# A change to a kernel

A Trainium2 kernel in Tile. Each change is traced through the code before it is run; then its result is given, and at the end why.

## The inputs

From the reference program:

~~~python
D_MODEL = 1024
BATCH = 1
SEQ = 1024
DEPTH = 2
CTX_LEN = 256
GRID_W = 64
CHUNK = 64
EPS = 1e-6
MLSTM_HEAD_DIM = 128
MLSTM_WIDTH = D_MODEL // 2
MLSTM_HEADS = MLSTM_WIDTH // MLSTM_HEAD_DIM
S5_WIDTH = D_MODEL - MLSTM_WIDTH
S5_GROUP = 16
S5_GROUPS = S5_WIDTH // S5_GROUP
S5_STATE = 64
GDN_HEAD_DIM = 128
GDN_WIDTH = D_MODEL
GDN_HEADS = GDN_WIDTH // GDN_HEAD_DIM
FFN_HIDDEN = ((8 * D_MODEL + 3 * 256 - 1) // (3 * 256)) * 256
EVEN_IN = 4 * MLSTM_WIDTH + 4 * MLSTM_HEADS + S5_WIDTH
ODD_IN = 4 * GDN_WIDTH + 4 * GDN_HEADS
kernel_name = "hybrid_mlstm_s5_gdn_prefix_dit"
~~~

The reference program's inputs, by name, type and shape:

~~~text
x: float32 [1, 1024, 1024]
c: float32 [1, 1024]
ctx: float32 [1, 256, 1024]
c_ctx: float32 [1024]
ada_w: float32 [2, 1024, 6144]
ada_b: float32 [2, 6144]
norm1_w: float32 [2, 1024]
norm2_w: float32 [2, 1024]
ffn_w1: float32 [2, 1024, 2816]
ffn_w3: float32 [2, 1024, 2816]
ffn_w2: float32 [2, 2816, 1024]
final_norm_w: float32 [1024]
ev_w_in: float32 [1, 1024, 2576]
ev_i_bias: float32 [1, 2, 4]
ev_f_bias: float32 [1, 2, 4]
ev_head_norm_w: float32 [1, 512]
ev_lam_re: float32 [1, 2, 32, 64]
ev_lam_im: float32 [1, 2, 32, 64]
ev_log_dt: float32 [1, 2, 32]
ev_b_re: float32 [1, 2, 32, 64, 16]
ev_b_im: float32 [1, 2, 32, 64, 16]
ev_c_re: float32 [1, 2, 32, 16, 64]
ev_c_im: float32 [1, 2, 32, 16, 64]
ev_d: float32 [1, 512]
ev_w_glu: float32 [1, 512, 1024]
ev_w_out: float32 [1, 1024, 1024]
od_w_in: float32 [1, 1024, 4128]
od_conv_w: float32 [1, 3, 3, 1, 3072]
od_a_log: float32 [1, 2, 8]
od_dt_bias: float32 [1, 2, 8]
od_head_norm_w: float32 [1, 1024]
od_w_out: float32 [1, 1024, 1024]
~~~

## The kernel

This version passes the check below. Parts that the changes do not touch are left out, as marked.

~~~python
from contextlib import ExitStack
import concourse.bass as bass
import concourse.tile as tile
from concourse import mybir
F32 = mybir.dt.float32
F32R = mybir.dt.float32r
BF16 = mybir.dt.bfloat16
I32 = mybir.dt.int32
AF = mybir.ActivationFunctionType
ALU = mybir.AluOpType
AX = mybir.AxisListType
PSUM = bass.MemoryType.PSUM
DRAM = bass.MemoryType.DRAM
P = 128
D = 1024
KB = D // P
NCTX = 256
NLAT = 1024
T = NCTX + NLAT
NCH = T // P
CHUNKS = [(0, 256), (256, 512), (768, 512)]
EPS = 1e-6
BIG = -1.0e30
# ... lines 24 to 30 stand in the diff
F3, F4 = 18, 12
G1, G2, G3 = 2, 2, 14
N1, N2, N3, M2 = 40, 45, 68, 12
W1, W2, NI, NJ, NP, NK, NQ, NR = 1, 2, 2, 2, 4, 2, 10, 8
self_end = object()
class Kernel:
    def __init__(self, tc, ins, out, dumps=None, stop=None):
        self.tc = tc
        self.nc = tc.nc
        self.ins = ins
        self.out = out
        self.dumps = dumps or {}
        self.stop = stop
    def dump(self, name, ap):
        if name in self.dumps:
            self.nc.sync.dma_start(out=self.dumps[name], in_=ap)
    def pool(self, name, bufs=1, space=None, st=None, other=False):
        if other:
            self.tc.swap_default_side()
            try:
                return self.pool(name, bufs, space, st)
            finally:
                self.tc.swap_default_side()
        kw = {} if space is None else {"space": space}
        if space is not DRAM:
            kw["reuse_waits"] = "tile"
        return (st or self.ctx).enter_context(self.tc.tile_pool(name=name, bufs=bufs, **kw))
    def open_banks(self, d, m, c=0):
        self.banks.close()
        self.psd = self.pool("psd", d, PSUM, st=self.banks)
        self.psm = self.pool("psm", m, PSUM, st=self.banks)
        self.psc = self.pool("psc", c, PSUM, st=self.banks) if c else None
    def tri(self, out, fill_keep, fill_else, base, chan, step, op):
        nc = self.nc
        nc.gpsimd.memset(out, fill_keep)
        nc.gpsimd.affine_select(out=out, in_=out, pattern=[[step, out.shape[-1]]], compare_op=op,
                                fill=fill_else, base=base, channel_multiplier=chan)
    def constants(self):
        nc, c = self.nc, self.const
        self.ident = c.tile([P, P], F32, name="ident")
        self.tri(self.ident, 0.0, 1.0, 0, 1, -1, ALU.not_equal)
        self.ones = c.tile([P, P], F32, name="ones")
        nc.vector.memset(self.ones, 1.0)
    def rsqrt(self, out, v, pool, shape, iters=3):
        nc = self.nc
        t = pool.tile(shape, I32, name="rs_i")
        nc.vector.tensor_scalar(out=t, in0=v.bitcast(I32), scalar1=1, scalar2=None,
                                op0=ALU.logical_shift_right)
        nc.vector.tensor_scalar(out=out.bitcast(I32), in0=t, scalar1=-1.0, scalar2=float(0x5F3759DF),
                                op0=ALU.mult, op1=ALU.add)
        a = pool.tile(shape, F32, name="rs_a")
        for _ in range(iters):
            nc.vector.tensor_tensor(out=a, in0=out, in1=out, op=ALU.mult)
            nc.vector.scalar_tensor_tensor(out=a, in0=a, scalar=-0.5, in1=v, op0=ALU.mult, op1=ALU.mult)
            nc.vector.scalar_tensor_tensor(out=out, in0=a, scalar=1.5, in1=out, op0=ALU.add, op1=ALU.mult)
    def load_w(self, w, r0, kb, cols, n=P, pool=None, place=None):
        nc = self.nc
        cols = cols if isinstance(cols, tuple) else (cols,)
        m = n * len(cols)
        raw = self.wraw.tile([P, KB * P], F32, name="w_raw")[:, :kb * m].rearrange("p (k n) -> p k n", n=m)
        for j, c in enumerate(cols):
            nc.sync.dma_start(out=raw[:, :, j * n:(j + 1) * n], in_=w[r0:r0 + kb * P, c:c + n].rearrange("(k p) n -> p k n", p=P))
        pool = pool or self.wsp
        place = place or [pool.tile([P, KB * P], F32R, name=f"w_{p}") for p in ("hi", "lo")]
        hi, lo = (t[:, :kb * m].rearrange("p (k n) -> p k n", n=m) for t in place)
        nc.scalar.copy(out=hi, in_=raw)
        self.w_lo_engine.tensor_tensor(out=lo, in0=raw, in1=hi.bitcast(F32), op=ALU.subtract)
        return hi, lo
    def mm3(self, ps, lhs, rhs, first, last):
        (lh, ll), (rh, rl) = lhs, rhs
        mm = self.nc.tensor.matmul
        mm(ps, lh, rh, start=first, stop=False)
        mm(ps, lh, rl, start=False, stop=False)
        mm(ps, ll, rh, start=False, stop=last)
# ... lines 105 to 111 stand in the diff
    def cond_vectors(self, cp):
        nc, ins = self.nc, self.ins
        rows = cp.tile([16, P], F32, name="c_rows")
        nc.sync.dma_start(out=rows[0:8], in_=ins["c"].rearrange("b (k p) -> (b k) p", p=P))
        nc.sync.dma_start(out=rows[8:16], in_=ins["c_ctx"].rearrange("(k p) -> k p", p=P))
        th = cp.tile([16, P], F32, name="c_th")
        nc.scalar.activation(out=th, in_=rows, func=AF.Tanh, scale=0.5)
        nc.vector.scalar_tensor_tensor(out=th, in0=th, scalar=1.0, in1=rows, op0=ALU.add, op1=ALU.mult)
        ps = self.psm.tile([P, 512], F32, name="c_ps", tag="pm")
        nc.tensor.transpose(ps[:, :16], th, self.ident[:16, :16])
        self.svec = self.const.tile([P, KB, 32], F32, name="svec")
        nc.vector.memset(self.svec, 0.0)
        nc.vector.tensor_scalar(out=self.svec[:, :, 0:2], in0=ps[:, :16].rearrange("p (v k) -> p k v", v=2),
                                scalar1=0.5, scalar2=None, op0=ALU.mult)
        self.mod = self.const.tile([P, 2, 48, 2], F32, name="mod")
        self.amod = self.const.tile([P, 2, 2, KB, 2], F32, name="amod")
    def cond_columns(self, cp):
        nc, ins = self.nc, self.ins
        self.adab = self.const.tile([P, 2, 48], F32, name="adab")
        for i in range(2):
            br = cp.tile([48, P], F32, name=f"b_rows{i}")
            nc.sync.dma_start(out=br, in_=ins["ada_b"][i].rearrange("(k p) -> k p", p=P))
            pb = self.psm.tile([P, 512], F32, name="b_ps", tag="pm")
            nc.tensor.transpose(pb[:, :48], br, self.ident[:48, :48])
            nc.vector.tensor_copy(self.adab[:, i], pb[:, :48])
        nr = cp.tile([64, P], F32, name="n_rows")
        nc.sync.dma_start(out=nr[0:16], in_=ins["norm1_w"].rearrange("i (k p) -> (i k) p", p=P))
        nc.sync.dma_start(out=nr[16:32], in_=ins["norm2_w"].rearrange("i (k p) -> (i k) p", p=P))
        nc.sync.dma_start(out=nr[32:36], in_=ins["ev_head_norm_w"].rearrange("i (k p) -> (i k) p", p=P))
        nc.sync.dma_start(out=nr[36:40], in_=ins["ev_d"].rearrange("i (k p) -> (i k) p", p=P))
        nc.sync.dma_start(out=nr[40:48], in_=ins["od_head_norm_w"].rearrange("i (k p) -> (i k) p", p=P))
        pn = self.psm.tile([P, 512], F32, name="n_ps", tag="pm")
        nc.tensor.transpose(pn[:, :48], nr[:48], self.ident[:48, :48])
        self.ncols = self.const.tile([P, 48], F32, name="ncols")
        nc.vector.tensor_copy(self.ncols, pn[:, :48])
        self.hnw = self.const.tile([P, 4], F32, name="hnw")
        nc.vector.tensor_scalar(out=self.hnw, in0=self.ncols[:, 32:36], scalar1=0.5, scalar2=None, op0=ALU.mult)
    def cond_steps(self, i, m):
        nc = self.nc
        w = self.ins["ada_w"][i]
        ps = self.psm.tile([P, 512], F32, name="a_ps", tag="pm")
        for k in range(KB):
            raw = self.araw.tile([P, D], F32, name="a_raw", tag="a_raw")
            self.last_load = nc.sync.dma_start(out=raw, in_=w[k * P:(k + 1) * P, m * D:(m + 1) * D]).ins
# ... lines 156 to 178 left out
    def norm_rstd(self, ssum_cols, n, scale=1.0 / D):
# ... lines 180 to 190 left out
    def norm_feed(self, key, b, x, first=0, last=KB - 1):
# ... lines 192 to 201 left out
        if b == last:
# ... lines 203 to 211 left out
    def acts(self, ci):
        n = CHUNKS[ci][1]
        pool = self.hy2 if ci == 2 else self.hy
        return tuple(pool.tile([P, KB, n], F32R, name=f"h{p}{ci}") for p in "hl")
    def norm_part(self, i, s, ci, o, n, hs, rstd=None):
# ... lines 217 to 229 left out
        last = None
        for b in range(KB):
# ... lines 232 to 235 left out
            if last is not None:
                low(b - 1, last)
            last = tmp
            yield
        low(KB - 1, last)
    side = iter(())
    def pull(self, n=1):
        for _ in range(n):
            if next(self.side, self_end) is self_end:
                return
    def set_side(self, pieces):
        for _ in self.side:
            pass
# ... lines 249 to 265 left out
    def load_x(self, hs):
# ... lines 267 to 269 left out
        junk = hs[2][1].rearrange("p k t -> p (k t)")[:, :D]
        for ci, (t0, n) in enumerate(CHUNKS):
# ... lines 272 to 275 left out
            for j in range(n // P):
                raw = self.araw.tile([P, D], F32, name="x_raw", tag="a_raw")
# ... lines 278 to 293 left out
    def even_consts(self):
        nc, c = self.nc, self.const
        self.cum = []
        for r in range(2):
            m = c.tile([P, P], F32, name=f"cum{r}")
            nc.gpsimd.memset(m, 1.0)
            nc.gpsimd.affine_select(out=m, in_=m, pattern=[[1 - 2 * r, P]], compare_op=ALU.is_ge,
                                    fill=0.0, base=0, channel_multiplier=2 * r - 1)
# ... lines 302 to 305 left out
        for r in range(2):
            f = self.small.tile([P, P], F32, name="mk_f")
            nc.gpsimd.memset(f, 0.0)
            nc.gpsimd.affine_select(out=f, in_=f, pattern=[[1 - 2 * r, P]], compare_op=ALU.is_ge,
                                    fill=BIG, base=0, channel_multiplier=2 * r - 1)
# ... lines 311 to 313 left out
    def even_select(self, c):
        nc = self.nc
        self.sel = c.tile([P, 8, P], BF16, name="g_sel")
        for r in range(2):
            for h in range(4):
                f = self.small.tile([P, P], F32, name="mk_f")
                nc.gpsimd.memset(f, 0.0)
                for b in range(2):
                    nc.gpsimd.affine_select(out=f, in_=f, pattern=[[0, P]], compare_op=ALU.not_equal, fill=1.0,
                                            base=-(64 * b + 32 * r + h), channel_multiplier=1)
                nc.gpsimd.tensor_copy(self.sel[:, r * 4 + h], f)
    def onehot(self, out, row):
        nc = self.nc
        nc.gpsimd.memset(out, 0.0)
        nc.gpsimd.affine_select(out=out, in_=out, pattern=[[0, out.shape[-1]]], compare_op=ALU.not_equal,
                                fill=1.0, base=-row, channel_multiplier=1)
# ... lines 330 to 358 left out
        for ci, (t0, n) in enumerate(CHUNKS):
# ... lines 360 to 362 left out
    def mlstm_gates(self, gk):
# ... lines 364 to 396 left out
        bp = gp.tile([P, NCH, 2, 32], F32, name="g_bp")
        lp = gp.tile([P, NCH, 2, 32], F32, name="g_lp")
        nc.vector.memset(bp, 0.0)
        nc.vector.memset(lp, 0.0)
        for r in range(2):
            nc.vector.tensor_copy(bp[:, :, r, 0:4], bcol[:, r])
# ... lines 403 to 410 left out
        for c0 in range(0, NCH, 4):
            k = min(4, NCH - c0)
            pt = self.psm.tile([P, 512], F32, name="g_pt", tag="pm")
            for c in range(k):
                nc.tensor.transpose(pt[:64, c * P:(c + 1) * P], bp[:, c0 + c].rearrange("p r x -> p (r x)"), self.ident)
# ... lines 416 to 477 left out
    def mlstm_load(self, h, t, dp, wp):
# ... lines 479 to 483 left out
        with self.tc.issue_after(self.last_load):
            load("kT", 1, dp)
            load("qT", 0, dp)
            load("so", 3, dp)
    def mlstm_states(self, h, t, dp, wp):
        nc = self.nc
        kT, vT = t["kT"], t["vT"]
# ... lines 491 to 493 left out
        for c0, k in ((0, 4), (6, 4), (4, 2)):
            pt = self.psd.tile([P, 512], F32, name="k_pt", tag="pd")
            for c in range(k):
                nc.tensor.transpose(pt[:, c * P:(c + 1) * P], kT[:, (c0 + c) * P:(c0 + c + 1) * P], self.ident)
# ... lines 498 to 518 left out
    def mlstm_weights(self, g, t, u, sp):
# ... lines 520 to 522 left out
        for c in range(k):
            sl = slice((c0 + c) * P, (c0 + c + 1) * P)
            nc.tensor.matmul(pst[:, c * P:(c + 1) * P], t["kT"][:, sl], t["qT"][:, sl], start=True, stop=True)
# ... lines 526 to 592 left out
    def mlstm_outputs(self, dp, wp, sp):
        ts = [{} for _ in range(4)]
        us = [{} for _ in self.GROUPS]
# ... lines 596 to 623 left out
    def take(gen, n):
        for _ in range(n):
            if next(gen, self_end) is self_end:
                return
            yield
    def emit(self, *streams):
        for _ in self.merge(streams):
            pass
# ... lines 632 to 638 left out
    def take(gen, n):
        for _ in range(n):
            if next(gen, self_end) is self_end:
                return
            yield
    def run_pieces(self, *streams):
        with self.tc.manual_schedule(engines={mybir.EngineType.PE}):
            for _ in self.merge(streams):
                pass
    @staticmethod
    def merge(streams):
        turns = sorted(((j + 0.5) / n, i) for i, (_, n) in enumerate(streams) for j in range(n))
        for _, i in turns:
            if next(streams[i][0], self_end) is not self_end:
                yield
        for g, _ in streams:
# ... lines 655 to 837 left out
    def s5_out_matrices(self):
# ... lines 839 to 841 left out
        with ExitStack() as s1:
# ... lines 843 to 851 left out
            for q in range(4):
                kt = p.tile([P, 240], F32, name="s5_kt", bufs=2)
                for r in range(2):
# ... lines 855 to 879 left out
                    else:
                        V.tensor_copy(kt[:, 0:112], pk[:, 0:112])
                        mid = kt[:, 112:128]
                        V.tensor_tensor(out=mid, in0=mid, in1=pk[:, 112:128], op=ALU.add)
                        V.scalar_tensor_tensor(out=mid, in0=eye, scalar=self.ncols[:, 36 + q:37 + q], in1=mid, op0=ALU.mult, op1=ALU.add)
# ... lines 885 to 893 left out
        for ub, ci in [(ub, ci) for ci in range(3) for ub in range(3)] + [(3, ci) for ci in range(3)]:
# ... lines 895 to 906 left out
    def s5_states(self, sp, tp):
# ... lines 908 to 937 left out
        for i in range(1, C):
            f0, b0, f1, b1 = fslot(i - 1), bslot(i - 1), fslot(i), bslot(i)
            t1 = tp.tile([P, 2, 16, 2], F32, name="s5_t1")
            t2 = tp.tile([P, 2, 16, 2], F32, name="s5_t2")
# ... lines 942 to 986 left out
    def entry(self, hs, mp, keep, st):
# ... lines 988 to 994 left out
        def emit(gen, n=1000):
            for _ in self.take(gen, n):
                pass
        x = self.load_x(hs)
        with ExitStack() as s1:
# ... lines 1000 to 1002 left out
            next(poles)
# ... lines 1004 to 1076 left out
    def split_y(self, k, ci, y, scale=None, engine=None):
# ... lines 1078 to 1086 left out
        for ci in self.ys:
# ... lines 1088 to 1096 left out
    def out_proj(self, i, w_out, chunks, first, after, begun, places):
        nc = self.nc
        ys = self.ys
        for ci in chunks:
# ... lines 1101 to 1110 left out
        def block(d, w, ci, mid=0):
            update(d, ci, self.dense(w, lambda k: (ys[ci][0][:, k], ys[ci][1][:, k]), KB, CHUNKS[ci][1], mid=mid))
        half = KB // 2
        with self.in_pe_order():
            for d, (w, ps) in enumerate(begun):
                for ci in chunks:
                    for _ in self.out_products(w, {ci: ps[ci]}, (KB - 1,)):
                        pass
# ... lines 1119 to 1126 left out
        for ci in chunks:
            for d in range(half, KB):
                block(d, ws[d - half], ci, 1 if d == half else 2)
                self.pull(1 if d == half else 2)
# ... lines 1131 to 1133 left out
    def ffn(self, i, chunks, hs, w0, st, cond, unit, after, ready):
# ... lines 1135 to 1141 left out
        def up(m, w, mid=0):
            gh = gp.tile([P, nt], F32R, name="g_hi")
            gl = gp.tile([P, nt], F32R, name="g_lo")
            for ci in chunks:
                t0, n = CHUNKS[ci][0] - T + nt, CHUNKS[ci][1]
                rhs = lambda k: (hs[ci][0][:, k], hs[ci][1][:, k])
                p1 = self.dense(w[0], rhs, KB, n, mid=mid)
                self.pull(mid)
                p3 = self.dense(w[1], rhs, KB, n, mid=4 * mid)
                self.pull(5 * mid)
# ... lines 1152 to 1166 left out
        def down(ms, last):
            nw = 4 if len(ms) < 3 else 2
            load = lambda d0, place=None: self.load_w(w2, ms[0] * P, len(ms), d0 * P, n=nw * P, place=place)
            if not last:
# ... lines 1171 to 1180 left out
            for ci in chunks:
                n = min(unit, CHUNKS[ci][1])
                for o in range(0, CHUNKS[ci][1], n):
                    for d in range(KB):
# ... lines 1185 to 1188 left out
                        self.pull((0, 1, 0, 1, 2, 2, 2, 2)[d])
# ... lines 1190 to 1192 left out
        up(0, w0, 1)
        self.set_side(iter(()))
        self.order.close()
        def more(m):
            up(m, self.ffn_load(i, m))
            for _ in range(8 if m == 1 else 4):
                next(cond, None)
# ... lines 1200 to 1205 left out
    def layer0(self):
# ... lines 1207 to 1273 left out
        places = ([wr.tile([P, KB * P], F32R, name=f"w_{p}") for p in ("hi", "lo")] for _ in range(KB // 2))
        self.hs = self.out_ffn(0, w_out, (0, 1, 2), begun, places, wst.close, [(0, 5)] + [(1, m) for m in range(6)], self.layer1_norm,
                               lambda: self.early_w.append(self.load_w(self.ins["od_w_in"][0], 0, KB, 0 if self.early_w else D)))
    def out_ffn(self, i, w_out, chunks, begun, places, between, cond, after, ready=lambda: None):
# ... lines 1278 to 1282 left out
        hs, hn = {}, {}
# ... lines 1284 to 1286 left out
        w0 = []
        self.order = ExitStack()
        self.out_proj(i, w_out, chunks, lambda: w0.extend(self.ffn_load(i, 0)), norm2, begun, places)
        between()
        with ExitStack() as s0:
            if cond:
                self.araw = self.pool("araw", 2, st=s0, other=True)
            self.ffn(i, chunks, hs, w0, s0, self.cond_many(cond), 512 if i == 0 else 256, lambda ci, o, n: after(ci, o, n, hn), ready)
# ... lines 1295 to 1303 left out
    def odd_consts(self, c, kp):
# ... lines 1305 to 1307 left out
        self.sel3 = kp.tile([P, 20, P], BF16, name="sel3")
        s1 = ExitStack()
        with s1:
# ... lines 1311 to 1313 left out
            for b in (0, 64, 96):
                nc.gpsimd.affine_select(out=f, in_=f, pattern=[[-1, 20], [0, P]], compare_op=ALU.not_equal,
                                        fill=1.0, base=-b, channel_multiplier=1)
            nc.vector.tensor_copy(self.sel3, f)
            m = self.om = {}
            def tri(name, parts):
                f = t.tile([P, P], F32, name="m_f")
                nc.gpsimd.memset(f, 1.0)
                for p0, p1, up in parts:
                    s = 1 if up else -1
                    nc.gpsimd.affine_select(out=f[p0:p1], in_=f[p0:p1], pattern=[[s, P]], compare_op=ALU.is_ge,
                                            fill=0.0, base=-s * p0, channel_multiplier=-s)
# ... lines 1326 to 1372 left out
    def gdn_gate_rows(self, hs, w, ci, mid=0):
        t0, n = CHUNKS[ci]
        ps = self.dense(w, lambda k: (hs[ci][0][:, k], hs[ci][1][:, k]), KB, n, mid=mid)
# ... lines 1376 to 1414 left out
        self.gdec = gk.tile(S, F32, name="dg_dec")
        nc.scalar.activation(out=self.gdec, in_=self.gtot, func=AF.Exp)
        gED = gk.tile([P, 8, 2, 2, NCH], F32, name="dg_ED")
        self.gE, self.gD = gED[:, :, 0], gED[:, :, 1]
        self.gED = gED
        self.gpre = gk.tile([P, 8, 3, 2, NCH], F32, name="dg_pre")
        col, row, end = (self.gpre[:, :, a].rearrange("p h r c -> p r c h") for a in (0, 1, 2))
        for r in range(2):
            nc.vector.tensor_tensor(out=col[:, r], in0=self.lnb[:, r], in1=self.gcum[:, r], op=ALU.subtract)
            nc.scalar.copy(out=row[:, r], in_=self.gcum[:, r])
            nc.vector.tensor_tensor(out=end[:, r], in0=col[:, r], in1=self.gtot[:, r], op=ALU.add)
        self.gF = gk.tile([P, 8, 8], F32, name="dg_F")
        self.hw1 = gk.tile([P, 8], F32, name="dg_hw")
        tmp.close()
    def conv_taps(self):
        nc = self.nc
        self.wcv = self.const.tile([P, 24, 9], F32, name="wcv")
        for q in range(3):
            rows = self.wraw.tile([P, KB * P], F32, name="w_raw")
            nc.sync.dma_start(out=rows[:9], in_=self.ins["od_conv_w"][0].rearrange("a b o n -> (a b o) n")[:, q * D:(q + 1) * D])
            pt = self.psm.tile([P, 512], F32, name="cv_pt", tag="pm")
            for b in range(KB):
                nc.tensor.transpose(pt[:, b * 9:b * 9 + 9], rows[:9, b * P:(b + 1) * P], self.ident[:9, :9])
            nc.vector.tensor_copy(self.wcv[:, q * KB:(q + 1) * KB].rearrange("p b t -> p (b t)"), pt[:, :72])
    def conv_images(self, st):
        nc = self.nc
        cp = self.pool("cv", 1, st=st)
        self.img = []
        for i in range(2):
            g = cp.tile([P, 18, 66], F32, name=f"img{i}")
            l = cp.tile([P, NCTX + 2], F32, name=f"row{i}")
            nc.gpsimd.memset(g, 0.0)
            nc.gpsimd.memset(l, 0.0)
            self.img.append((g, l))
        self.nimg = 0
    def conv_input(self, hs, w, img, chunks, mid=0):
        nc = self.nc
        g, l = img
        for ci in chunks:
            t0, n = CHUNKS[ci]
            ps = self.dense(w, lambda k: (hs[ci][0][:, k], hs[ci][1][:, k]), KB, n, mid=mid)
            if ci == 0:
                nc.scalar.copy(out=l[:, 1:1 + NCTX], in_=ps)
# ... lines 1458 to 1465 stand in the diff
        if blk not in self.early:
            w = self.load_w(self.ins["od_w_in"][0], 0, KB, w0)
            self.conv_input(hs, w, img, (0, 1, 2) if with_ctx else (1, 2), mid=mid)
        wc = lambda i: self.wcv[:, blk, i:i + 1]
        off = NCTX if with_ctx else 0
        units = [(out[:, 0:NCTX], (NCTX,), {i: l[:, i - 3:i - 3 + NCTX] for i in (4, 3, 5)})] if with_ctx else []
        for hf in range(2):
            taps = {}
            for i in (4, 0, 1, 2, 3, 5, 6, 7, 8):
                dy, dx = divmod(i, 3)
                taps[i] = g[:, 8 * hf + dy:8 * hf + dy + 8, dx:dx + 64]
            units.append((out[:, off + 512 * hf:off + 512 * hf + 512], (8, 64), taps))
        for o, shape, taps in units:
            n = o.shape[-1]
            acc = self.psc.tile([P, 512], F32, name="cv_acc", tag="pc")[:, :n]
            a = acc.rearrange("p (r c) -> p r c", c=64) if len(shape) == 2 else acc
            for i, src in taps.items():
                if i == 4:
                    nc.scalar.activation(out=a, in_=src, func=AF.Copy, scale=wc(4))
                else:
                    nc.vector.scalar_tensor_tensor(out=a, in0=src, scalar=wc(i), in1=a, op0=ALU.mult, op1=ALU.add)
            th = pool.tile([P, 512], F32, name="cv_th")
            nc.scalar.activation(out=th[:, :n], in_=acc, func=AF.Tanh, scale=0.5)
            nc.vector.scalar_tensor_tensor(out=o, in0=th[:, :n], scalar=1.0, in1=acc, op0=ALU.add, op1=ALU.mult)
            next(self.base, None)
    def to_tokens(self, src, nch, dst, ssq, pool):
        nc = self.nc
        for c0 in range(0, nch, 4):
            k = min(4, nch - c0)
            with self.tc.high_priority(offset=HP):
                pt = self.psm.tile([P, 512], F32, name="tt_ps", tag="pm")
                for c in range(k):
                    nc.tensor.transpose(pt[:, c * P:(c + 1) * P], src[:, (c0 + c) * P:(c0 + c + 1) * P], self.ident)
                if dst is not None:
                    t = pool.tile([P, 512], F32, name="tt_t")
                    nc.scalar.copy(out=t[:, :k * P], in_=pt[:, :k * P])
                    nc.sync.dma_start(out=dst[:, c0:c0 + k].rearrange("p c d -> p (c d)"), in_=t[:, :k * P])
                if ssq is not None:
                    sq = pool.tile([P, P], F32, name="tt_sq", bufs=1)
                    for c in range(k):
                        nc.scalar.activation(out=sq, in_=pt[:, c * P:(c + 1) * P], func=AF.Square, accum_out=ssq[:, c0 + c:c0 + c + 1])
            yield
    def gdn_gate(self, hs, hw, ci, qp, n=1):
        nc = self.nc
# ... lines 1510 to 1516 stand in the diff
            nc.sync.dma_start(out=self.z_dr[h, :, t0 - NCTX:t0 - NCTX + nt], in_=zz)
# ... lines 1518 to 1531 stand in the diff
        if last:
            start()
        self.conv_block(hs, h * P, h, qT, False, qp)
        kqv[1] = qT
# ... lines 1536 to 1545 stand in the diff
        nc = self.nc
        kT = kqv[0]
        if h == 7:
            for _ in range(L1):
                yield
        NQ = NCH + self.LCH
        e3 = pool.tile([P, 3, 2, NCH], F32, name="d_e3")
        ssq = pool.tile([P, NQ], F32, name="d_ss")
        lkq = pool.tile([P, NQ], F32, name="d_lkq")
        ks, qs = slice(0, NCH), slice(NCH, NQ)
        ei3, rows = self.ei3[h % 2], self.rows3[h % 2]
        def logs(sl):
            nc.vector.tensor_scalar(out=ssq[:, sl], in0=ssq[:, sl], scalar1=0.25, scalar2=EPS, op0=ALU.mult, op1=ALU.add)
            self.log_half(lkq[:, sl], ssq[:, sl], -0.6931471805599453, pool, NQ)
        def factors():
            lkb = lkq[:, ks].unsqueeze(1)
            nc.vector.tensor_tensor(out=e3.rearrange("p a r c -> p (a r) c"), in0=self.gpre[:, h].rearrange("p a r c -> p (a r) c"),
                                    in1=lkb.to_broadcast([P, 6, NCH]), op=ALU.add)
            for o, n in ((0, 1), (64, 2)):
                nc.scalar.copy(out=ei3[:, o:o + 32 * n].rearrange("p (b x) -> p b x", x=32)[:, :, :20],
                               in_=e3[:, 1].rearrange("p r c -> p (r c)").unsqueeze(1).to_broadcast([P, n, 20]))
            nc.scalar.activation(out=self.gED[:, h], in_=e3[:, 1:3], func=AF.Exp)
        def eps_factor():
            lq = lkq[:, qs]
            nc.vector.tensor_tensor(out=lq, in0=lkq[:, 2:NCH], in1=lq, op=ALU.subtract)
            nc.scalar.activation(out=self.gF[:, h], in_=lq, func=AF.Exp, scale=2.0)
        together = kqv[1] is not None
        if h == 0:
            for _ in range(K0):
                yield
        yield from self.to_tokens(kT, NCH, self.kt_dr[h], ssq[:, ks], qp)
        if together:
            qT = kqv[1]
            yield from self.to_tokens(qT, self.LCH, None, ssq[:, qs], qp)
            with self.tc.high_priority(offset=HP):
                logs(slice(0, NQ))
                factors()
                eps_factor()
        else:
            with self.tc.high_priority(offset=HP):
                logs(ks)
                factors()
        ej = e3[:, 0]
        for _ in range(K1 if together else Y1):
# ... lines 1590 to 1597 left out
        for _ in range(Y2):
# ... lines 1599 to 1601 left out
        if not together:
            for _ in range(L2):
                yield
            qT = kqv[1]
            yield from self.to_tokens(qT, self.LCH, None, ssq[:, qs], qp)
# ... lines 1607 to 1609 left out
        for c0 in (2, 6):
            for r in range(2):
# ... lines 1612 to 1614 left out
                e = qp.tile([P, 512], F32, name="d_qE")
# ... lines 1616 to 1620 left out
        for c0, k in ((0, 2), (2, 4), (6, 4)):
            gm = []
            cs = slice(c0, c0 + k)
            for r in range(2):
# ... lines 1625 to 1628 left out
                e = qp.tile([P, 512], F32, name=f"d_e{r}")
# ... lines 1630 to 1632 left out
            yield
            pk = self.psm.tile([P, 512], F32, name="d_pk", tag="pm")
            for c in range(k):
                sl = slice((c0 + c) * P, (c0 + c + 1) * P)
                nc.tensor.matmul(pk[:, c * P:(c + 1) * P], kT[:, sl], kT[:, sl], start=True, stop=True)
            ca = qp.tile([P, 4, P], F32, name="d_ca")[:, :k]
            caf = ca.rearrange("p c t -> p (c t)")
            nc.gpsimd.tensor_tensor(out=caf, in0=gm[0][:, :k * P], in1=gm[1][:, :k * P], op=ALU.add)
            nc.vector.scalar_tensor_tensor(out=caf, in0=pk[:, :k * P], scalar=-1.0, in1=caf, op0=ALU.mult, op1=ALU.mult)
            nc.sync.dma_start(out=self.ca_dr[h, :, cs], in_=ca)
            for b in range(4):
                nc.sync.dma_start(out=self.bl_dr[b, h, cs].rearrange("c j i -> j c i"), in_=ca[32 * b:32 * b + 32, :, 32 * b:32 * b + 32])
            if c0 >= 2:
                pq = self.psm.tile([P, 512], F32, name="d_pq", tag="pm")
                for c in range(k):
                    cc = c0 + c
                    nc.tensor.matmul(pq[:, c * P:(c + 1) * P], kT[:, cc * P:(cc + 1) * P], qT[:, (cc - 2) * P:(cc - 1) * P], start=True, stop=True)
                for r in range(2):
                    a = gm[r]
                    nc.vector.tensor_tensor(out=a, in0=pq, in1=a, op=ALU.mult)
                    nc.sync.dma_start(out=self.at_dr[h, r, :, c0 - 2:c0 - 2 + k].rearrange("p c t -> p (c t)"), in_=a)
            yield
        while kqv[2] is None:
            yield
        if not together:
            for _ in range(K2):
                yield
        yield from self.to_tokens(kqv[2], NCH, self.v_dr[h], None, qp)
    def base_prepare(self, pool):
        nc = self.nc
        self.bx = pool.tile([P, 3, 32, 32], F32, name="b_x")
        nc.vector.memset(self.bx[:, 0], 0.0)
        self.bm = pool.tile([P, 32, 32], BF16, name="b_m")
        f = self.bx[:, 1]
        nc.gpsimd.memset(f, 1.0)
        for b in range(4):
            s = -1 if b % 2 == 0 else 1
            fb = f[32 * b:32 * b + 32]
            nc.gpsimd.affine_select(out=fb, in_=fb, pattern=[[-s, 32], [s, 32]], compare_op=ALU.is_ge, fill=0.0, base=0, channel_multiplier=0)
        nc.gpsimd.tensor_copy(self.bm, f)
    def gdn_base(self, h0, nh, pool):
        nc = self.nc
        x = self.bx[:, 0]
        for b in range(4):
# ... lines 1677 to 1685 stand in the diff
                    e.tensor_tensor(out=tv, in0=x[:, 0:j, j:j + 1].to_broadcast([P, j, m]), in1=x[:, j:j + 1, j + 1:].to_broadcast([P, j, m]), op=ALU.mult)
                    d = x[:, 0:j, j + 1:]
                else:
                    tv = tv.rearrange("p (i k) -> p i k", k=j)
                    e.tensor_tensor(out=tv, in0=x[:, j + 1:, j:j + 1].to_broadcast([P, m, j]), in1=x[:, j:j + 1, 0:j].to_broadcast([P, m, j]), op=ALU.mult)
                    d = x[:, j + 1:, 0:j]
                e.tensor_tensor(out=d, in0=d, in1=tv, op=ALU.add)
            yield
        diag = lambda v: self.bx[:, v].rearrange("p j i -> p (j i)")[:, ::33]
        nc.vector.memset(diag(0), 1.0)
        xt, rt = self.bx[:, 1], self.bx[:, 2]
        nc.vector.tensor_tensor(out=xt, in0=x.rearrange("p j i -> p i j"), in1=self.bm, op=ALU.mult)
        nc.vector.tensor_tensor(out=rt, in0=x, in1=xt.rearrange("p i j -> p j i"), op=ALU.subtract)
        nc.vector.memset(diag(2), 1.0)
        for b in range(4):
            nc.sync.dma_start(out=self.bo_dr[b, h0:h0 + nh].rearrange("h c v j i -> (h c) v j i"), in_=self.bx[32 * b:32 * b + 10 * nh])
    def gdn_places(self):
        (a0, b0), (a1, b1) = (tuple(h.bitcast(F32).rearrange("p k t -> p (k t)") for h in self.acts(ci)) for ci in (0, 1))
        n = NCH * P
        cube = lambda t, k: t.rearrange("p (c t) -> p c t", c=k)
        self.c0 = a1[:, :3 * n].rearrange("p (c v t) -> p c v t", v=3, t=P)
        self.oz = [cube(t[:, :n], NCH) for t in (a0, b0)]
        rest = [b1[:, 512 * i:512 * i + 512] for i in range(8)] + [a0[:, n:n + 512], b0[:, n:n + 512]]
        self.inv = {nm: [cube(t, 4) for t in rest[2 * i:2 * i + 2]] for i, nm in enumerate(("q", "r1", "r2", "w1", "c1"))}
        for nm, t, o in (("c1", a1, 3 * n), ("w1", a0, n + 512), ("r2", b0, n + 512)):
            self.inv[nm].insert(0, cube(t[:, o:o + 2 * P], 2))
        for t in (self.c0, *self.oz):
            self.nc.gpsimd.memset(t, 0.0)
    def gdn_load_blocks(self, h):
        nc = self.nc
        for b in range(4):
            nc.sync.dma_start(out=self.c0[32 * b:32 * b + 32, :, :, 32 * b:32 * b + 32], in_=self.bo_dr[b, h].rearrange("c v j i -> j c v i"))
        for b in range(4):
            o = 32 * (b ^ 1)
            nc.sync.dma_start(out=self.oz[0][32 * b:32 * b + 32, :, o:o + 32], in_=self.ca_dr[h, 32 * b:32 * b + 32, :, o:o + 32])
    def gdn_load_halves(self, h):
        for b in range(2):
            o = 64 * (1 - b)
            self.blocks_dma = self.nc.sync.dma_start(out=self.oz[1][64 * b:64 * b + 64, :, o:o + 64], in_=self.ca_dr[h, 64 * b:64 * b + 64, :, o:o + 64])
    def gdn_load(self, h, dp):
        t = {}
        for nm, n, src in (("vt", T, self.v_dr[h].rearrange("p c d -> p (c d)")), ("kt", T, self.kt_dr[h].rearrange("p c d -> p (c d)")), ("kT", T, self.k_dr[h]),
                           ("q0", NLAT, self.q_dr[h, 0]), ("q1", NLAT, self.q_dr[h, 1]), ("at0", NLAT, self.at_dr[h, 0].rearrange("p c t -> p (c t)")),
                           ("at1", NLAT, self.at_dr[h, 1].rearrange("p c t -> p (c t)"))):
# ... lines 1730 to 1734 left out
    def gdn_inverse(self, h, t=None):
# ... lines 1736 to 1739 left out
        st = [{} for _ in range(3)]
# ... lines 1741 to 1752 left out
        def right(g, lv):
# ... lines 1754 to 1768 left out
            elif t:
# ... lines 1770 to 1796 left out
    def gdn_recur(self, h, t, rp):
        nc = self.nc
        kT, Y = t["kT"], t["Y"]
# ... lines 1800 to 1809 left out
        for i in range(NCH):
# ... lines 1811 to 1815 left out
            else:
                pk, rr = banks("e_pk"), tiles("e_rr")
                for r, c in enumerate(cc):
                    nc.tensor.matmul(pk[r], kT[:, sl[r]], S[r], start=True, stop=True)
# ... lines 1820 to 1827 left out
            last = i == NCH - 1
            for r, c in enumerate(cc):
                if not last:
# ... lines 1831 to 1844 left out
            late = [lambda r=r, c=c, u=u[r], last=last: nc.tensor.matmul(place(c), at[r][:, c - 2], u, start=False, stop=last)
                    for r, c in enumerate(cc)] if out else []
            if not last:
# ... lines 1848 to 1894 left out
    def layer1(self):
# ... lines 1896 to 1904 left out
        self.bo_dr = dr.tile([4, 8, NCH, 3, 32, 32], F32, name="bo_dr")
        hs = self.hs
        s1 = ExitStack()
        self.conv_images(s1)
        self.early = (8, 0)
        w = self.early_w
        sg = ExitStack()
        wg = self.gdn_gate_weights(self.pool("dgr", 1, st=sg))
        self.conv_input(hs, w[0], self.img[0], (0, 1))
        self.pull(1)
        self.conv_input(hs, w[1], self.img[1], (1,))
        self.pull(1)
        self.gdn_gate_rows(hs, wg, 0, 9)
        self.gdn_gate_rows(hs, wg, 1)
        self.conv_input(hs, w[0], self.img[0], (2,))
        self.conv_input(hs, w[1], self.img[1], (2,))
        self.gdn_gate_rows(hs, wg, 2)
        self.order.close()
        self.xst.close()
        sc, sb = ExitStack(), ExitStack()
        gk = self.pool("dg", 1, st=sc, other=True)
        self.gdn_gates(gk)
        sg.close()
        oc = self.pool("oc", 1, st=sc, other=True)
        kp = self.pool("dk", 1, st=s1)
        self.odd_consts(oc, kp)
        bp = self.pool("db", 1, st=sb, other=True)
        self.base_prepare(bp)
        order = ExitStack()
        order.enter_context(self.in_pe_order())
        self.open_banks(3, 3, 2)
        with s1:
            qp = self.pool("dq", 2, st=s1)
            tp = self.pool("dT", 1, st=s1)
            self.rows3 = []
            for i in range(2):
                t = kp.tile([P, P], BF16, name=f"rows3_{i}")
                nc.vector.memset(t, 0.0)
                self.rows3.append(t)
            self.ei3 = []
            for i in range(2):
                t = kp.tile([P, P], F32, name=f"ei3_{i}")
                nc.vector.memset(t, 0.0)
# ... lines 1948 to 1960 stand in the diff
            self.gdn_load_blocks(0)
            self.gdn_load_halves(0)
            inverse = self.gdn_inverse(0)
            n = G2
            for j, x in enumerate(hw):
                self.gdn_gate(hs, [x], 2, qp, n)
                if j == 0:
                    self.set_side(inverse)
                    n = G3
            self.set_side(iter(()))
        self.h2st.close()
        self.open_banks(4, 4)
        self.gdn_heads(bp, sb)
        order.close()
        self.out_ffn(1, self.w_out, (1, 2), self.begun, self.out_places, self.between, [], self.final)
        self.set_side(iter(()))
        self.order.close()
        self.xst.close()
        self.h2st.close()
        sc.close()
        self.fst.close()
    def gdn_heads(self, bp, sb):
        nc = self.nc
        nc.vector.tensor_scalar(out=self.hw1, in0=self.ncols[:, 40:48], scalar1=0.5, scalar2=None, op0=ALU.mult)
        self.nc.vector.tensor_scalar(out=self.gF, in0=self.gF, scalar1=EPS / (0.5 * 128.0 ** -0.5) ** 2, scalar2=None, op0=ALU.mult)
        self.w_out = w_out = self.ins["od_w_out"][0]
        sf, sl = ExitStack(), ExitStack()
        fp = self.pool("ef", 1, st=sf)
        rp = self.pool("er", 2, st=sl)
        d1 = self.pool("eb", 1, st=sl)
        s6 = ExitStack()
        d0 = self.pool("ea", 1, st=s6)
        base = self.base
        t = self.gdn_load(0, d0)
        self.gdn_masks(t, range(3), True)
        finish = iter(())
        for h in range(8):
            with self.tc.high_priority(offset=HP):
                next(finish, None)
            if h < 7:
                with self.tc.issue_after(self.blocks_dma.ins):
                    tn = self.gdn_load(h + 1, (d0, d1)[(h + 1) % 2])
                if h == 1:
                    for _ in base:
                        pass
                    base = self.gdn_base(6, 2, bp)
                    with self.tc.issue_after(tn["dma"].ins):
                        next(base)
# ... lines 2009 to 2035 left out
            while True:
                with self.tc.high_priority(offset=HP):
                    n = next(recur, None)
                if n is None:
                    break
                for _ in range(n):
                    next(fill, None)
                if h == 0 or 2 <= h <= 4:
                    next(base, None)
            for _ in fill:
                pass
# ... lines 2047 to 2049 left out
        for _ in base:
            pass
        with self.tc.high_priority(offset=HP):
            next(finish)
        self.hy = left
        places = []
        for ci in (1, 0):
# ... lines 2057 to 2061 left out
        for d in (1, 2):
            w = ws[1] if d == 1 else self.load_w(w_out, 0, KB, 2 * P, place=places.pop())
            ps = {ci: self.out_bank(ci, d == 1) for ci in (1, 2)}
            for _ in self.out_products(w, ps, range(KB - 1)):
                pass
            if d == 1:
                for _ in finish:
                    pass
# ... lines 2070 to 2072 left out
        def between():
# ... lines 2074 to 2077 left out
            self.finw = self.fin.tile([P, D], F32, name="fin_w", bufs=1)
            nc.sync.dma_start(out=self.finw, in_=self.ins["final_norm_w"].rearrange("(o n) -> o n", o=1).to_broadcast([P, D]))
        self.between = between
    def final(self, ci, o, n, _):
# ... lines 2082 to 2084 left out
        for j in range(n // P):
            ot = self.fin.tile([P, D], F32, name="fin_o")
# ... lines 2087 to 2103 left out
def kernel(**inputs):
# ... lines 2105 to 2113 left out
    out = nc.dram_tensor("out_0_dram", (1, NLAT, D), F32, kind="ExternalOutput").ap()
# ... lines 2115 to 2118 left out
~~~

## The check

Each version is built for the chip and then run in the instruction-level simulator with its race detector on. The run must end, and the outputs must be finite and agree with the reference within bounds. A version can fail by a data race, a semaphore race, a deadlock, NaN or inf, wrong values, a read of memory that it has not written, or a refusal by the build. The simulator fills memory that was never written with NaN and refuses most reads of bytes that still belong to an earlier tile. Tile gives a tile its slot at its first write; tiles of one tag take their slots in the order in which the code first writes them, while other ready work may be reordered; a deadlock over slots is found when the kernel is built. The race detector takes semaphore waits and drains, with what follows from them, as order. Queue order serves between TensorE's matmuls and transposes, except in the row-tile case below; on another engine it does not order a compute instruction's write after an earlier compute instruction's read, whatever the distance. It also counts as data races, when nothing orders them, two engines on one PSUM bank and 32-partition quadrant, reads included; two matmuls from different row tiles of one tiling mode into one bank and quadrant; and two Pool instructions in which different Q7 cores both read or both write the same 16 partitions, the cores being counted from each operand's start partition. A wait on an engine's compute instruction covers its earlier compute instructions. Most reads of SBUF or PSUM bytes last written under another tensor's name are refused, padding included.

## Change 1, to the kernel above

~~~diff
--- before.py
+++ after.py
@@ -24,7 +24,7 @@
 FFN = 2816
 HP = 400
 Y1, Y2 = 6, 2
-K0, K1, K2 = 3, 3, 3
+K0, K1, K2 = 4, 7, 3
 R0, R1, R2, R3 = 3,1,1,2
 F1, F2 = 20,8
 L1, L2 = 4,2
@@ -105,7 +105,9 @@
     def dense(self, w, rhs, kb, n, c0=0, order=None, mid=0):
         ps = self.psd.tile([P, 512], F32, name="pd")
         for j, k in enumerate(order or range(kb)):
-            if mid and j == kb // 2:
+            if isinstance(mid, tuple):
+                self.pull(mid.count(j))
+            elif mid and j == kb // 2:
                 self.pull(mid)
             self.mm3(ps[:, :n], (w[0][:, k, c0:c0 + P], w[1][:, k, c0:c0 + P]), rhs(k), j == 0, j == kb - 1)
         return ps[:, :n]
@@ -1458,8 +1460,8 @@
             else:
                 r0 = 1 + (t0 - NCTX) // 64
                 nc.scalar.copy(out=g[:, r0:r0 + n // 64, 1:65], in_=ps.rearrange("p (r c) -> p r c", c=64))
-            self.pull(mid)
-    def conv_block(self, hs, w0, blk, out, with_ctx, pool, mid=1):
+            self.pull(len(mid) - 1 if isinstance(mid, tuple) else mid)
+    def conv_block(self, hs, w0, blk, out, with_ctx, pool, mid=(3, 5)):
         nc = self.nc
         g, l = img = self.img[self.nimg % 2]
         self.nimg += 1
@@ -1510,7 +1512,7 @@
         t0, nt = CHUNKS[ci]
         for h, w in hw:
             ps = self.dense(w, lambda k: (hs[ci][0][:, k], hs[ci][1][:, k]), KB, nt, mid=n)
-            self.pull(n)
+            self.pull(len(n) - 1 if isinstance(n, tuple) else n)
             zz = qp.tile([P, 512], F32, name="cv_th")
             nc.scalar.activation(out=zz, in_=ps, func=AF.Tanh, scale=0.5)
             nc.vector.scalar_tensor_tensor(out=zz, in0=zz, scalar=1.0, in1=ps, op0=ALU.add, op1=ALU.mult)
@@ -1518,14 +1520,14 @@
     def gdn_gate_w(self, h):
         return self.load_w(self.ins["od_w_in"][0], 0, KB, 3 * D + h * P)
     LATE = 6
-    def gdn_project(self, hs, h, tp, qp, kp):
+    def gdn_project(self, hs, h, tp, qp, kp, bp):
         last = h == 7
         kqv = [None] * 3
         def start():
             self.set_side(self.gdn_keys(h, kqv, kp, qp))
             self.pull()
         kT = tp.tile([P, T], F32, name="d_fT", bufs=3)
-        self.conv_block(hs, D + h * P, 8 + h, kT, True, qp, 2 if last else 1)
+        self.conv_block(hs, D + h * P, 8 + h, kT, True, qp, (2, 3, 5, 6) if last else (3, 5))
         kqv[0] = kT
         self.nc.sync.dma_start(out=self.k_dr[h], in_=kT)
         qT = tp.tile([P, NLAT], F32, name="d_qT", bufs=2)
@@ -1536,10 +1538,14 @@
         if h < self.LATE:
             w = self.gdn_gate_w(h)
             for ci in (1, 2):
-                self.gdn_gate(hs, [(h, w)], ci, qp)
+                self.gdn_gate(hs, [(h, w)], ci, qp, (3, 5))
         vT = tp.tile([P, T], F32, name="d_fT", bufs=3)
         if not last:
             start()
+        if h in (3, 7):
+            for _ in self.base:
+                pass
+            self.base = self.gdn_base(0 if h == 3 else 3, 3, bp)
         self.conv_block(hs, 2 * D + h * P, 16 + h, vT, True, qp)
         kqv[2] = vT
     def gdn_keys(self, h, kqv, pool, qp):
@@ -1677,9 +1683,9 @@
             nc.sync.dma_start(out=x[32 * b:32 * b + 10 * nh], in_=self.bl_dr[b, h0:h0 + nh].rearrange("h c j i -> (h c) j i"))
         yield
         for j in range(1, 31):
-            for r, e in ((0, nc.vector), (1, nc.gpsimd)):
+            e, m = nc.vector, 31 - j
+            for r in range(2):
                 t = pool.tile([P, 256], F32, name=f"b_t{r}")
-                m = 31 - j
                 tv = t[:, :j * m]
                 if r == 0:
                     tv = tv.rearrange("p (k i) -> p k i", i=m)
@@ -1948,13 +1954,7 @@
                 self.ei3.append(t)
             self.base = iter(())
             for h in range(8):
-                if h == 4:
-                    self.base = self.gdn_base(0, 3, bp)
-                self.gdn_project(hs, h, tp, qp, kp)
-            for _ in self.base:
-                pass
-            self.base = self.gdn_base(3, 3, bp)
-            next(self.base)
+                self.gdn_project(hs, h, tp, qp, kp, bp)
             hw = [(h, self.gdn_gate_w(h)) for h in range(self.LATE, 8)]
             self.gdn_gate(hs, hw, 1, qp, G1)
             self.gdn_places()
~~~

### Trace

1. Hunks in order.
   - `K0, K1, K2 = 4, 7, 3`: idle turns in `gdn_keys`.
   - `dense`: a tuple `mid` pulls `mid.count(j)` side pieces before product j. Tags `pd` and `pm` interleave on the PE.
   - `conv_input` and `conv_block`: closing pull `len(mid) - 1`, default `mid=(3, 5)`.
   - `gdn_gate`: the same closing pull.
   - `gdn_project`: gains `bp`. The K conv gets `(2, 3, 5, 6)` or `(3, 5)`, and the gate gets `(3, 5)`. At h of 3 or 7 the old base is drained and a new `gdn_base` made (`bx`, `bl_dr`, `bo_dr`).
   - `gdn_base`: both triangles go to `nc.vector`; tiles `b_t0`, `b_t1`.
   - `layer1`: the base set-up and the lone `next(self.base)` go.

2. Types of `mid`. Could an integer caller break, or a tuple reach arithmetic? `conv_input(hs, w[0], self.img[0], (0, 1))` keeps `mid=0`, so `elif mid and j == kb // 2` is false and `pull(0)` does nothing. `gdn_gate_rows(hs, wg, 0, 9)` and the `G1`, `G3` gates pass integers. In `ffn`, `4 * mid` sees 0 or 1. Tuples arrive only through `conv_block` and `gdn_gate`, where both closing pulls test the type. The positional `(2, 3, 5, 6)` lands on `mid` after `pool`. All names resolve.

3. Pull counts. With `(3, 5)`, j=3 and j=5 give one piece each and the close gives one, so 3 per chunk where the old code gave 2. With `(2, 3, 5, 6)` it is 4+3 = 7. Can the side generator run ahead of its inputs? For h below 7, `start()` comes after the Q conv, and the `together` test reads `kqv[1] is not None`, which is true. The V input is held by `while kqv[2] is None: yield`, and `kqv[2] = vT` follows the V conv. A pull past the end returns through `self_end`.

4. Head 7 is the tight case. `if last: start()` precedes the Q conv, so `together` is false. `start()` pulls 1, then Q chunks 1 and 2 give 3 each, so 7 turns pass before `kqv[1] = qT`. The generator spends L1 = 4 turns, then `to_tokens(kT, NCH, ...)` yields for c0 = 0, 4, 8, which is 3 more. After that come the Y1 loop of 6 and the Y2 loop of 2 (their bodies are partly left out), and then L2 = 2 yields before `qT = kqv[1]`. Turn 7 stops at the last token group, so None is not read.

5. Does the drain in `set_side` ever spin? `for _ in self.side: pass` on keys(h-1) would loop for ever with `kqv[2]` None. It runs in head h's `start()`, after `gdn_project(h-1)` ended with `kqv[2] = vT`. Keys(7) is drained by `self.set_side(inverse)`, after head 7's V conv. Each drain terminates.

6. Slots of `d_fT`, 3 buffers, first written in the order k0, v0, k1, v1, k2. v1 takes k0's slot; its first write lies in V of head 1, after `start()` has drained keys(0), so every reader of k0 is already ahead in PE order. k2 takes v0's slot after the same drain. Head 7: k7 takes v5's slot, and keys(5) was drained in head 6's `start()`. The denser pulls only move readers earlier. `d_qT`, 2 buffers: q2 replaces q0, whose readers are drained too. No cycle arises here.

7. Side pieces inside a `dense` with a tuple `mid` now fall at two places, or at four in head 7's K conv, while one `pd` bank is open. Could the PE wait on something behind it? The printed `pm` pieces, such as `d_pk` and `tt_ps`, are written and evacuated by ACT or DVE within one piece. Their inputs come from the earlier K, Q or V conv, whose matmuls precede them on the PE. `cv_acc` in `psc` is written by ACT and DVE alone. The pieces at lines 1590 to 1632 are partly left out, so their slots cannot be traced; the idle counts K0 and K1 alter when they run, not their order among themselves. No printed wait points forward.

8. Is the moved base fed? At h == 3, `self.base` is `iter(())`, so the drain is empty. `gdn_base(0, 3)` reads `self.bl_dr[b, h0:h0 + nh]`, heads 0 to 2. Keys(2) writes the last of these and was drained by the `start()` standing above the new block. At h == 7, heads 3 to 5 are read, and keys(6) was already drained before the Q conv. So each DRAM write precedes its read in the code, and the tracked dependency makes the load wait.

9. Turns of the base. V of head 3 has 3 units (one context, two latent), hence 3 `next` calls. Heads 4 to 6 give 3+2+3 = 8 each, 24, and K and Q of head 7 give 5, so 32 in all. The generator yields once after the loads and once for each j = 1..30, so call 32 runs the tail that stores to `bo_dr`. The explicit drain then finds it finished. `gdn_load_blocks(0)` reads head 0 of `bo_dr` after that.

10. The second base takes 3 calls in V of head 7: loads, j = 1, j = 2. Its loads overwrite `bx[:, 0]` after the first base's stores read it; both are accesses to one tile and are tracked. `gdn_heads` takes up `base = self.base`, steps it in head 0 and exhausts it at h == 1 before `gdn_base(6, 2, bp)`. The removed bare `next(base)` is replaced by the first of the three calls, and nothing later assumes j = 1 is still to come.

11. Vector for both triangles. At j = 1, m = 30: r = 0 updates `x[:, 0:1, 2:]`, r = 1 updates `x[:, 2:, 0:1]`. At j = 15, m = 16, a product has 240 elements, within `[P, 256]`. At j = 30, m = 1, it has 30. The r = 1 operands, `x[:, j + 1:, j:j + 1]` and `x[:, j:j + 1, 0:j]`, are disjoint from r = 0's targets. `e` and `m` are set before use.

12. Operand rules. The Trainium skill's VectorE page warns of two SBUF inputs starting in different quadrants; here `x`, `tv` and `d` all start at partition 0. That page also warns that queue order does not make a same-engine read after write safe, as between the product into `tv` and the add into `d`. Both go through tiles, on which semaphores are generated. The fp32 multiply and add are unchanged. Partitions 30 and 31 hold zeros from `nc.vector.memset(self.bx[:, 0], 0.0)`, so nothing unwritten is read.

13. Weighing. The riskiest new access is the load of `bl_dr` heads 0 to 2 during head 3; it is closed by `start()` standing before `if h in (3, 7):`, after whose `set_side` all of keys(2) is emitted. What remains is a slot cycle on the PE through unseen pieces, which no printed line suggests. The forecast is a pass.

Verdict before the run: it passes the check (chance of passing: 88 in 100).

### Result

The version passed the check.

## Why change 1 passed

A near version produced NaN or inf:

~~~text
NonfiniteError: bl_dr_15044 has 8192 nan elements, 26.666666666666668%
~~~

From that version to this one:

~~~diff
--- before.py
+++ after.py
@@ -1521,5 +1521,5 @@
         return self.load_w(self.ins["od_w_in"][0], 0, KB, 3 * D + h * P)
     LATE = 6
-    def gdn_project(self, hs, h, tp, qp, kp):
+    def gdn_project(self, hs, h, tp, qp, kp, bp):
         last = h == 7
         kqv = [None] * 3
@@ -1543,4 +1543,8 @@
         if not last:
             start()
+        if h in (3, 7):
+            for _ in self.base:
+                pass
+            self.base = self.gdn_base(0 if h == 3 else 3, 3, bp)
         self.conv_block(hs, 2 * D + h * P, 16 + h, vT, True, qp)
         kqv[2] = vT
@@ -1951,11 +1955,5 @@
             self.base = iter(())
             for h in range(8):
-                if h == 3:
-                    self.base = self.gdn_base(0, 3, bp)
-                if h == 7:
-                    for _ in self.base:
-                        pass
-                    self.base = self.gdn_base(3, 3, bp)
-                self.gdn_project(hs, h, tp, qp, kp)
+                self.gdn_project(hs, h, tp, qp, kp, bp)
             hw = [(h, self.gdn_gate_w(h)) for h in range(self.LATE, 8)]
             self.gdn_gate(hs, hw, 1, qp, G1)
~~~

The easiest break was the moved `gdn_base(0, 3)`. Its first `next` emits loads from `self.bl_dr[b, h0:h0 + nh]`, heads 0 to 2. In this version the generator is made under `if h in (3, 7):`, after head 3's `start()`. The pulls up to there, with the `for _ in self.side: pass` inside `set_side` to finish whatever is left, have by then emitted all of `gdn_keys(2)`, so every store comes earlier in the code and the load can depend on it.

The near version made the generator in `layer1`, before `gdn_project` of head 3. The `next(self.base, None)` after the K conv's first unit then emitted the loads while keys(2) was unfinished. A load traced before a store gets no tracked dependency on it.

The message fits. One load covers 3 × 10 × 32 × 32 = 30720 elements, and 8192 is 8 × 1024, or 26.67%. That is likely head 2's groups `(2, 4), (6, 4)`, with `(0, 2)` already stored.

The rule comes from the code's emission order and the check's NaN fill. Before the change, `if h == 4:` gave the protection, since head 3's `start()` had already run. The second base reads heads 3 to 5; head 6's `start()` drained keys(5), so both placements are safe there.

On a chip. No chip run of this version is shown, and a pass in the simulator leaves that open.

The trace in hindsight. The forecast was right. Step 8 decided it: `start()` standing above the new block drains keys(2) before heads 0 to 2 are read; the near run confirms that this placement matters.

Step 12 is false in "Partitions 30 and 31 hold zeros" for the second base: `nc.vector.memset(diag(0), 1.0)` has put ones on their diagonal by then. The loads leave out 32b + 30 and 32b + 31 for each b from 0 to 3, eight partitions in all; they are written memory, so the step's conclusion stands.

The counts recompute: 7 turns before `kqv[1]` is set, 32 base calls, 240 product elements at j = 15.

Step 7 rested partly on left-out lines; the result settles its open doubt about a slot deadlock when the kernel is built.

To carry over. When a generator that loads from DRAM is moved earlier, find the place where its first `next` falls and check that the generator storing those bytes has emitted those stores by then, for the last head or block read.
